# A change to a kernel

A Trainium2 kernel in raw Bass. Each change is traced through the code before it is run; then its result is given, and at the end why.

## The inputs

From the reference program:

~~~python
D_MODEL = 1024
BATCH = 1
SEQ = 512
DEPTH = 2
CHUNK = 64
Q_BLOCK = 128
N_HEADS = 8
QK_NOPE_DIM = 128
QK_ROPE_DIM = 64
V_HEAD_DIM = 128
Q_LORA_RANK = 512
KV_LORA_RANK = 256
ROPE_THETA = 10000.0
MAX_POS_OFFSET = 16384
CONV_WIDTH = 3
D_FF = ((8 * D_MODEL // 3 + 255) // 256) * 256
RMS_EPS = 1e-6
N_MLA_LAYERS = (DEPTH + 1) // 2
N_CONV_LAYERS = DEPTH // 2
MLA_IN_DIM = Q_LORA_RANK + KV_LORA_RANK + QK_ROPE_DIM
kernel_name = "hybrid_mla_shortconv_swiglu_trunk"
_drawn_inputs = setup_inputs
def setup_inputs(seed: int = 0) -> dict:
    key = jax.random.key(seed)
    ks = jax.random.split(key, 24)
    def w(k, shape, fan_in):
        return jax.random.normal(k, shape, jnp.float32) * (fan_in ** -0.5)
    def gain(k, shape):
        return 1.0 + 0.05 * jax.random.normal(k, shape, jnp.float32)
    x = jax.random.normal(ks[0], (BATCH, SEQ, D_MODEL), jnp.float32)
    offset = jax.random.randint(ks[1], (BATCH, 1), 0, MAX_POS_OFFSET, dtype=jnp.int32)
    positions = (offset + jnp.arange(SEQ, dtype=jnp.int32)[None, :]).astype(jnp.int32)
    L_a, L_b = N_MLA_LAYERS, N_CONV_LAYERS
    return {
        "x": x,
        "positions": positions,
        "mla_norm": gain(ks[2], (L_a, D_MODEL)),
        "mla_w_in": w(ks[3], (L_a, D_MODEL, MLA_IN_DIM), D_MODEL),
        "mla_g_cq": gain(ks[4], (L_a, Q_LORA_RANK)),
        "mla_g_ckv": gain(ks[5], (L_a, KV_LORA_RANK)),
        "mla_w_uq": w(ks[6], (L_a, Q_LORA_RANK, N_HEADS * (QK_NOPE_DIM + QK_ROPE_DIM)), Q_LORA_RANK),
        "mla_w_ukv": w(ks[7], (L_a, KV_LORA_RANK, N_HEADS * (QK_NOPE_DIM + V_HEAD_DIM)), KV_LORA_RANK),
        "mla_w_o": w(ks[8], (L_a, N_HEADS * V_HEAD_DIM, D_MODEL), N_HEADS * V_HEAD_DIM),
        "conv_norm": gain(ks[9], (L_b, D_MODEL)),
        "conv_w_in": w(ks[10], (L_b, D_MODEL, 3 * D_MODEL), D_MODEL),
        "conv_w": w(ks[11], (L_b, CONV_WIDTH, D_MODEL), CONV_WIDTH),
        "conv_w_out": w(ks[12], (L_b, D_MODEL, D_MODEL), D_MODEL),
        "ffn_norm": gain(ks[13], (DEPTH, D_MODEL)),
        "ffn_w_gate": w(ks[14], (DEPTH, D_MODEL, D_FF), D_MODEL),
        "ffn_w_up": w(ks[15], (DEPTH, D_MODEL, D_FF), D_MODEL),
        "ffn_w_down": w(ks[16], (DEPTH, D_FF, D_MODEL), D_FF),
        "final_norm": gain(ks[17], (D_MODEL,)),
    }
def setup_inputs(seed=0):
    import zlib
    import numpy as np
    out = dict(_drawn_inputs(seed))
    spreads = {}
    factors = {'mla_norm': 3.256,
     'mla_g_cq': 5.611,
     'mla_g_ckv': 3.639,
     'ffn_norm': 3.196,
     'conv_norm': 4.398}
    for name, (base, spread) in spreads.items():
        noise = np.random.default_rng([zlib.crc32(name.encode()), seed]).standard_normal(out[name].shape)
        drawn = base * np.exp(spread * noise) if base else spread * noise
        out[name] = __import__('jax').numpy.asarray(drawn.astype(out[name].dtype))
    for name, factor in factors.items():
        out[name] = (out[name] * factor).astype(out[name].dtype)
    return out
~~~

## The kernel

This version passes the check below. Parts that the changes do not touch are left out, as marked.

~~~python
from collections import Counter
from contextlib import ExitStack, contextmanager
import math
import numpy as np
import concourse.bass as bass
from concourse import mybir
F32 = mybir.dt.float32
F32R = mybir.dt.float32r
I32 = mybir.dt.int32
ALU = mybir.AluOpType
ACT = mybir.ActivationFunctionType
AX_X = mybir.AxisListType.X
ds = bass.ds
P = 128
SEQ = 512
TOK = SEQ // P
D = 1024
KD = D // P
HEADS, NOPE, ROPE, VDIM = 8, 128, 64, 128
QRANK, KVRANK = 512, 256
KQ, KKV = QRANK // P, KVRANK // P
D_FF = (8 * D // 3 + 255) // 256 * 256
KF = D_FF // P
CONV = 3
EPS = 1e-6
SCALE = 1.0 / math.sqrt(NOPE + ROPE)
HALF = ROPE // 2
SLOT = KD * 2 * P
PAIRS = HEADS // 2
DOWN_K = [range(0, 8), range(8, 16), range(16, KF)]
UQ_N = KQ * 2 * (NOPE + ROPE)
UKV_N = KKV * 2 * (NOPE + VDIM)
KR_N = KD * 2 * ROPE
DOWN_N = [len(ks) * 2 * P for ks in DOWN_K]
DOWN_AHEAD = (DOWN_N * 3)[2:8]
VEC_ROWS = [("mla_norm", KD), ("mla_g_cq", KQ), ("mla_g_ckv", KKV), ("ffn_norm0", KD), ("conv_norm", KD),
            ("ffn_norm1", KD), ("final_norm", KD), ("conv_w", CONV * KD)]
VEC = {}
for _name, _rows in VEC_ROWS:
    VEC[_name] = sum(r for _, r in VEC_ROWS[:len(VEC)])
N_VEC = sum(r for _, r in VEC_ROWS)
FREQ, SIGN, HALF_PI, HEAD_MASK = N_VEC, N_VEC + 1, N_VEC + 2, N_VEC + 3
N_COLS = N_VEC + 5
PT_STEP = 3 * P
QN, QR = 0, 2 * SEQ
KN = QR + SEQ
VV = KN + 2 * SEQ
PT = [VV + TOK * 2 * VDIM, VV + TOK * 2 * VDIM + TOK * PT_STEP + P]
OO = PT[1] + TOK * PT_STEP + P
CKV = OO + (HEADS - KKV) * SEQ
MASK_Q = OO + HEADS * SEQ
MASK_K = MASK_Q + P
assert MASK_K + P <= KF * SEQ
PI_BELOW = 3.1415925
ROUND = 1.5 * 2.0 ** 23
FIRST_K = 4
FIRST_N = FIRST_K * 2 * P
WARM_UP = 20
MASKED = -float(2.0 ** 93)
Q_BANKS, K_BANKS, V_BANKS, TURNED, HEAD_BANKS = (4, 5, 6), (1, 2), (4, 5), ((7, 0, 7, 0), (7, 0, 6, 0)), (3, 7)
W_O_BANKS, DOWN_BANKS, CONV_OUT_BANKS = ((4, 5), (2, 6)), ((4, 5), (6, 7)), ((0, 1), (2, 3))
ROUND_USES = dict(b0=6, b1=3, b2=3, b3=3, b4=2, b5=2, b6=2, b7=4)
PROB = [[h * 1280 + x for x in (0, 128, 384, 768)] for h in range(2)]
def two_pi_parts():
    rest, parts = 2 * math.pi, []
    for _ in range(2):
        exponent = math.floor(math.log2(rest))
        unit = 2.0 ** (exponent - 11)
        parts.append(math.floor(rest / unit) * unit)
        rest -= parts[-1]
    return parts + [rest]
class Tally:
    def __init__(self):
        self.base, self.here, self.per, self.i = Counter(), Counter(), {}, None
    def add(self, name, k=1):
        self.here[name] += k
        return self.now(name)
    def now(self, name):
        n = self.base[name] + self.here[name]
        per = self.per.get(name, 0)
        return n if self.i is None or not per else self.i * per + n
    @contextmanager
    def loop(self, engine, rounds, **per):
# ... lines 84 to 89 left out
        self.here, self.per, self.i = Counter(), {}, None
def wait(engine, semaphore, count):
    if not (isinstance(count, int) and count == 0):
        engine.wait_ge(semaphore, count)
def turned_view(t, h, qi):
    c0 = PT[h] + qi * P
    return t[:, c0:c0 + TOK * PT_STEP].rearrange("p (j c) -> p j c", j=TOK)[:, 0:qi + 1, 0:P]
def build(nc, xt, positions, vectors, weights_in, out):
    with ExitStack() as ctx:
        def sb(name, cols, dt=F32):
            return ctx.enter_context(nc.sbuf_tensor(name, [P, cols], dt))
        def sem(name):
            return ctx.enter_context(nc.semaphore(name))
        xT = sb("xT", KD * SEQ)
        a_hi, a_lo = sb("a_hi", KD * SEQ, F32R), sb("a_lo", KD * SEQ, F32R)
        mid_hi, mid_lo = sb("mid_hi", KF * SEQ, F32R), sb("mid_lo", KF * SEQ, F32R)
        raw = [sb(f"raw{s}", SLOT) for s in range(2)]
        w_hi = [sb(f"w_hi{s}", SLOT, F32R) for s in range(2)]
        w_lo = [sb(f"w_lo{s}", SLOT, F32R) for s in range(2)]
        work = sb("work", 6 * SEQ)
        cos, sin = sb("cos", SEQ), sb("sin", SEQ)
        rstd = sb("rstd", SEQ)
        acc = sb("acc", SEQ)
        sq = sb("sq", SEQ)
        ident, ones = sb("ident", P), sb("ones", P)
        vec = sb("vec", N_COLS)
        row_max, exp_bias, row_sum, row_inv = (sb(n, 8) for n in ("row_max", "exp_bias", "row_sum", "row_inv"))
        token_rms = sb("token_rms", TOK)
        query_scale = sb("query_scale", TOK)
        eps = sb("eps", 1)
        bank = [ctx.enter_context(nc.psum_tensor(f"bank{b}", [P, SEQ], F32)) for b in range(8)]
        A, MID = (a_hi, a_lo), (mid_hi, mid_lo)
        LATENT = tuple(t[:, CKV:CKV + KKV * SEQ] for t in MID)
        HEAD_OUT = tuple(t[:, OO:OO + HEADS * SEQ] for t in MID)
        def tile(t, m, n=SEQ):
            return t[:, m * SEQ:m * SEQ + n]
        x_squares = [acc[:, :]] + [tile(work, m) for m in range(6)] + [sq[:, :]]
        def gain(name, m):
            return vec[:, ds(m + VEC[name], 1)] if not isinstance(m, int) else vec[:, VEC[name] + m:VEC[name] + m + 1]
        SWAPPED = ((slice(0, ROPE), slice(ROPE, P)), (slice(ROPE, P), slice(0, ROPE)))
        def tap(t, m):
            return vec[:, VEC["conv_w"] + t * KD + m:VEC["conv_w"] + t * KD + m + 1]
        def turned_bank(h, qi):
            return bank[TURNED[h][qi]][:, 0:(qi + 1) * P].rearrange("p (j c) -> p j c", c=P)
        x_loaded = [sem(f"x_loaded{m}") for m in range(KD)]
        positions_loaded, vectors_loaded = sem("positions_loaded"), sem("vectors_loaded")
        raw_loaded = [sem(f"raw_loaded{s}") for s in range(2)]
        first_loaded, first_hi, first_split = (sem(n) for n in ("first_loaded", "first_hi", "first_split"))
        hi_split = [sem(f"hi_split{s}") for s in range(2)]
        w_split = [sem(f"w_split{s}") for s in range(2)]
        chunk_done = [sem(f"chunk_done{s}") for s in range(2)]
        drained = [sem(f"drained{b}") for b in range(8)]
        operand_ready = sem("operand_ready")
        hi_taken = sem("hi_taken")
        x_squared = sem("x_squared")
        squared = sem("squared")
        taps_started = sem("taps_started")
        x_squares_added = sem("x_squares_added")
        query_squares_added = sem("query_squares_added")
        squares_added = sem("squares_added")
        stat_summed = sem("stat_summed")
        latent_scaled = sem("latent_scaled")
        key_rotated = sem("key_rotated")
        key_rest, key_ready = sem("key_rest"), sem("key_ready")
# ... lines 154 to 156 left out
        rms_spread = sem("rms_spread")
        rms_done = sem("rms_done")
        silu_done = sem("silu_done")
        angles_ready, trig_done = sem("angles_ready"), sem("trig_done")
        masks_made, ones_made, ident_made = sem("masks_made"), sem("ones_made"), sem("ident_made")
# ... lines 162 to 176 left out
        def _(sp):
            T = Tally()
            def load_x(m):
                sp.dma_start(tile(xT, m), xt[m * P:(m + 1) * P, :]).then_inc(x_loaded[m], 16)
            def load(s, c, n=SLOT):
                wait(sp, w_split[s], T.add(f"slot{s}") - 1)
                sp.dma_start(raw[s][:, 0:n].rearrange("p (o n) -> p o n", o=1),
                             weights_in[ds(c, 1), :, 0:n].rearrange("o p n -> p o n")).then_inc(raw_loaded[s], 16)
            def loads(c0, rounds, sizes):
                per = len(sizes)
                with T.loop(sp, rounds, slot0=per // 2, slot1=per // 2) as i:
                    for k, n in enumerate(sizes):
                        load(k % 2, i * per + (c0 + k), n)
                return c0 + rounds * per
            sp.dma_start(vec[:, :], vectors).then_inc(vectors_loaded, 16)
            sp.dma_start(raw[0][:, 0:FIRST_N], weights_in[0, :, 0:FIRST_N]).then_inc(first_loaded, 16)
            load_x(0)
            load_x(1)
            T.add("slot0")
            sp.dma_start(raw[0][:, FIRST_N:], weights_in[0, :, FIRST_N:]).then_inc(raw_loaded[0], 16)
            for m in range(2, KD):
                load_x(m)
            for c, n in enumerate([SLOT, SLOT, SLOT, KR_N, UKV_N, UQ_N]):
                if c > 0:
                    load(c % 2, c, n)
            c = loads(6, PAIRS - 1, [UQ_N, UKV_N])
            c = loads(c, 2, [SLOT] * 2)
            for layer in range(2):
                c = loads(c, KF // 2, [SLOT] * 2)
                c = loads(c, 2, DOWN_N * 2)
                if layer == 0:
                    c = loads(c, 8, [SLOT] * 2)
            for m in range(KD):
                sp.wait_ge(y_ready, m + 1)
                sp.dma_start(out[m * P:(m + 1) * P, :], tile(xT, m)).then_inc(out_stored, 16)
            sp.wait_ge(out_stored, 16 * KD)
        @block.gpsimd
        def _(pool):
            pool.dma_start(sin[:, :].bitcast(I32), positions.partition_broadcast(P)).then_inc(positions_loaded, 16)
            n = [0]
            def do(instruction):
                instruction.then_inc(own, 1)
                n[0] += 1
                pool.wait_ge(own, n[0])
            for m in range(1, KD):
                pool.wait_ge(x_squared, m + 1)
                add = pool.tensor_tensor(acc[:, :], acc[:, :], x_squares[m], ALU.add)
                if m < KD - 1:
                    do(add)
                else:
                    add.then_inc(x_squares_added, 1)
            do(pool.memset(ident[:, :], 0.0))
            pool.affine_select(out=ident[:, :], in_=ident[:, :], compare_op=ALU.not_equal, fill=1.0, base=0,
                               pattern=[[-1, P]], channel_multiplier=1).then_inc(ident_made, 1)
            for m in range(1, KQ):
                pool.wait_ge(squared, KKV + m + 1)
                if m > 1:
                    pool.wait_ge(query_squares_added, m - 1)
                pool.tensor_tensor(acc[:, :], acc[:, :], sq[:, :], ALU.add).then_inc(query_squares_added, 1)
            key, turned_key, part = tile(work, 0), tile(work, 1), tile(work, 2)
            pool.wait_ge(trig_done, 3)
            pool.wait_ge(drained[0], 2)
            do(pool.tensor_tensor(turned_key, key, cos[:, :], ALU.mult))
            for to, of in SWAPPED:
                do(pool.tensor_tensor(part[to, :], key[of, :], sin[of, :], ALU.mult))
            pool.tensor_tensor(turned_key, turned_key, part, ALU.add).then_inc(key_rotated, 1)
            def split(s, n=SLOT):
                pool.wait_ge(hi_split[s], T.add(f"slot{s}"))
                pool.tensor_tensor(w_lo[s][:, 0:n], raw[s][:, 0:n], w_hi[s][:, 0:n], ALU.subtract).then_inc(w_split[s], 1)
            T = Tally()
            T.add("slot0", 3)
            T.add("slot1", 3)
            split(0, UQ_N)
            with T.loop(pool, PAIRS - 1, slot0=1, slot1=1):
# ... lines 251 to 254 left out
        def _(pe):
            T = Tally()
            def open_bank(b):
                wait(pe, drained[b], T.add(f"b{b}") - 1)
            def taken(b):
                pe.wait_ge(drained[b], T.now(f"b{b}"))
            def product(o, lhs, rhs, start, stop):
                pe.matmul(o, lhs[0], rhs[0], start=start, stop=False, skip_group_check=True)
                pe.matmul(o, lhs[0], rhs[1], start=False, stop=False, skip_group_check=True)
                return pe.matmul(o, lhs[1], rhs[0], start=False, stop=stop, skip_group_check=True)
            def slot(s, c0):
                return w_hi[s][:, c0:c0 + P], w_lo[s][:, c0:c0 + P]
            def operand(buf, k):
                return tile(buf[0], k), tile(buf[1], k)
            def chunk(s, banks, buf, ks=range(KD), first=True, last=True, ready=None, n0=0):
                pe.wait_ge(w_split[s], T.add(f"slot{s}"))
                if first:
                    for b in banks:
                        open_bank(b)
                k_tiles(s, banks, buf, ks, first, last, ready, n0).then_inc(chunk_done[s], 1)
            def k_tiles(s, banks, buf, ks, first, last, ready=None, n0=0):
                for n, k in enumerate(ks):
                    if ready is not None:
                        pe.wait_ge(operand_ready, ready + k + 1)
                    for m, b in enumerate(banks):
                        mm = product(bank[b][:, :], slot(s, ((n0 + n) * len(banks) + m) * P), operand(buf, k),
                                     first and n == 0, last and n == len(ks) - 1)
                return mm
            def stat(b, tiles):
                if tiles:
                    pe.wait_ge(squares_added, T.add("added", tiles))
                open_bank(b)
                pe.matmul(bank[b][:, :], ones[:, :], acc[:, :], start=True, stop=True).then_inc(stat_summed, 1)
            def token_stat(b):
                open_bank(b)
                for j in range(TOK):
                    mm = pe.matmul(bank[b][:, j:j + 1], acc[:, j * P:(j + 1) * P], ones[:, 0:1], start=True, stop=True)
                mm.then_inc(stat_summed, 1)
            def spread(b, diagonals):
                open_bank(b)
                for j in range(TOK):
                    pe.wait_ge(token_scales, T.add("scales"))
                    mm = pe.matmul(bank[b][:, j * P:(j + 1) * P], ones[:, :], diagonals[:, j * P:(j + 1) * P], start=True, stop=True)
                mm.then_inc(rms_spread, 1)
            pe.wait_ge(ones_made, 1)
            for _ in range(WARM_UP):
                pe.matmul(bank[7][:, 0:P], ones[:, :], ones[:, :], start=True, stop=True)
            pe.wait_ge(first_split, 1)
            k_tiles(0, [0, 1], A, range(FIRST_K), True, False, 0)
            chunk(0, [0, 1], A, range(FIRST_K, KD), False, True, 0, n0=FIRST_K)
            T.add("b0")
            T.add("b1")
            pe.wait_ge(x_squares_added, 1)
            stat(7, 0)
            chunk(1, [2, 3], A)
            pe.wait_ge(w_split[0], T.add("slot0"))
            open_bank(4)
            open_bank(5)
            k_tiles(0, [4, 5], A, range(KD // 2), True, False)
            pe.wait_ge(squares_added, T.add("added", KKV - 1))
            token_stat(6)
            k_tiles(0, [4, 5], A, range(KD // 2, KD), False, True, n0=KD // 2).then_inc(chunk_done[0], 1)
            spread(7, sq)
            chunk(1, [0], A)
            made = KD
            def key(s, h):
# ... lines 321 to 324 left out
                if h == 1:
                    mm.then_inc(keys_done, 1)
            def query(s, m, ready=None):
                b = Q_BANKS[m]
                open_bank(b)
                for k in range(KQ):
                    if ready is not None:
                        pe.wait_ge(operand_ready, ready + k + 1)
                    mm = product(bank[b][:, :], slot(s, (k * 3 + m) * P), operand(A, k), k == 0, k == KQ - 1)
                if m == 2:
                    mm.then_inc(rotary_done, 1)
                if m == 1:
                    mm.then_inc(chunk_done[s], 1)
# ... lines 338 to 347 left out
            def scores():
                queries = [T.now("b4") - 1, T.now("b5") - 1]
                pe.wait_ge(rope_ready, T.add("rope"))
                for h in range(2):
# ... lines 352 to 355 left out
                    for qi in range(TOK):
                        L = (qi + 1) * P
# ... lines 358 to 454 left out
            def ffn(made):
                chunk(0, [0, 1], A, ready=made)
                stat(4, KD)
                chunk(1, [2, 3], A)
                with T.loop(pe, KF // 2 - 1, slot0=1, slot1=1, b0=1, b1=1, b2=1, b3=1):
                    chunk(0, [0, 1], A)
                    chunk(1, [2, 3], A)
                made += KD
                with T.loop(pe, 2, slot0=3, slot1=3, b4=1, b5=1, b6=1, b7=1):
                    for c in range(6):
                        banks, ks = DOWN_BANKS[c // 3], DOWN_K[c % 3]
                        if c % 3 < 2:
                            chunk(c % 2, banks, MID, ks, c % 3 == 0, False, ready=made if c < 3 else None)
                        else:
                            pe.wait_ge(w_split[c % 2], T.add(f"slot{c % 2}"))
                            for m, b in enumerate(banks):
                                for n, k in enumerate(ks):
                                    if c < 3 and m == 0:
                                        pe.wait_ge(operand_ready, made + k + 1)
                                    mm = product(bank[b][:, :], slot(c % 2, (n * 2 + m) * P), operand(MID, k), False, k == KF - 1)
                                mm.then_inc((tile_summed, chunk_done[c % 2])[m], 1)
                return made + KF
            made = ffn(made)
# ... lines 478 to 489 left out
            spread(1, work)
        @block.scalar
        def _(act):
            T = Tally()
            def split(s, n=SLOT):
                k = T.add(f"slot{s}")
                act.wait_ge(raw_loaded[s], k * 16)
                wait(act, chunk_done[s], k - 1)
                act.activation(w_hi[s][:, 0:n], raw[s][:, 0:n], ACT.Copy).then_inc(hi_split[s], 1)
            def rms(b, width):
                act.wait_ge(stat_summed, T.add("stat"))
                act.activation(bank[b][:, :], bank[b][:, :], ACT.Sqrt, bias=eps[:, 0:1], scale=1.0 / width).then_inc(rms_done, 1)
            def token_rms_of(b, width):
                act.wait_ge(stat_summed, T.add("stat"))
                act.activation(token_rms[:, :], bank[b][:, 0:TOK], ACT.Sqrt, bias=eps[:, 0:1], scale=1.0 / width).then_inc(drained[b], 1)
            def take(dst, src, scale=1.0):
                act.activation(dst, src, ACT.Copy, scale=scale).then_inc(hi_taken, 1)
            def square(src, dst, ring):
                if ring:
                    wait(act, squares_added, max(0, T.add("added") - ring))
                act.activation(dst, src, ACT.Square).then_inc(squared, 1)
            def banks_used(uses):
                for b, n in uses.items():
                    T.add(b, n)
            def square_drained(b, src, dst, ring):
                act.wait_ge(drained[b], T.add(f"b{b}"))
                square(src, dst, ring)
            def take_x(ms):
                for m in ms:
                    act.wait_ge(x_loaded[m], 16)
                    take(tile(a_hi, m), tile(xT, m), gain("mla_norm", m))
                    act.activation(x_squares[m], tile(xT, m), ACT.Square).then_inc(x_squared, 1)
            act.wait_ge(first_loaded, 16)
            act.activation(w_hi[0][:, 0:FIRST_N], raw[0][:, 0:FIRST_N], ACT.Copy).then_inc(first_hi, 1)
            act.wait_ge(vectors_loaded, 16)
            take_x(range(2))
            T.add("slot0")
            act.wait_ge(raw_loaded[0], 16)
            act.activation(w_hi[0][:, FIRST_N:], raw[0][:, FIRST_N:], ACT.Copy).then_inc(hi_split[0], 1)
            take_x(range(2, KD))
            split(1)
            act.wait_ge(ones_made, 1)
            rms(7, D)
            split(0)
            square_drained(0, tile(work, KQ), acc[:, :], 0)
            square_drained(1, tile(work, KQ + 1), sq[:, :], 1)
            split(1, KR_N)
            act.wait_ge(angles_ready, 1)
            act.activation(sin[:, :], cos[:, :], ACT.Sin, scale=vec[:, SIGN:SIGN + 1]).then_inc(trig_done, 1)
            act.activation(cos[:, :], cos[:, :], ACT.Abs).then_inc(trig_done, 1)
            act.wait_ge(trig_done, 2)
            act.activation(cos[:, :], cos[:, :], ACT.Sin, bias=vec[:, HALF_PI:HALF_PI + 1], scale=-1.0).then_inc(trig_done, 1)
            token_rms_of(6, KVRANK)
            square_drained(2, work[:, 0:SEQ], acc[:, :], 0)
            act.wait_ge(rms_spread, 1)
            square_drained(3, tile(work, 1), sq[:, :], 0)
            act.wait_ge(latent_scaled, 1)
            take(tile(LATENT[0], 0), tile(work, KQ))
            T.add("b7")
            act.wait_ge(drained[7], T.add("b7"))
            take(tile(LATENT[0], 1), tile(work, KQ + 1))
            split(0, UKV_N)
            for m in (2, 3):
                act.wait_ge(query_squares_added, m - 1)
                square_drained(2 + m, tile(work, m), sq[:, :], 0)
            split(1, UQ_N)
            act.wait_ge(chunk_done[1], T.now("slot1") - 1)
            for m in range(KQ):
                take(tile(a_hi, m), tile(work, m), gain("mla_g_cq", m))
            banks_used(dict(b0=1, b6=1))
            def keys():
                act.wait_ge(keys_done, T.add("keys"))
                for h, b in enumerate(K_BANKS):
                    take(tile(mid_hi[:, KN:], h), bank[b][:, :])
            def queries(s):
                act.wait_ge(chunk_done[s], T.now(f"slot{s}"))
                for h in range(2):
                    take(tile(mid_hi[:, QN:], h), bank[Q_BANKS[h]][:, :])
            def values(s):
                act.wait_ge(chunk_done[s], T.now(f"slot{s}"))
                for h, b in enumerate(V_BANKS):
                    take(tile(mid_hi[:, VV:], h), bank[b][:, :])
            def exps(h):
                for qi in range(TOK):
                    act.wait_ge(max_ready, T.add("max"))
                    k, L = h * TOK + qi, (qi + 1) * P
                    act.activation(work[:, PROB[h][qi]:PROB[h][qi] + L], bank[qi][:, 0:L], ACT.Exp, bias=exp_bias[:, k:k + 1],
                                   scale=query_scale[:, qi:qi + 1], accum_out=row_sum[:, k:k + 1]).then_inc(drained[qi], 1)
            def normalised(h):
                for qi in range(TOK):
                    act.wait_ge(inverse_ready, T.add("inverse"))
                    k, pr = h * TOK + qi, work[:, PROB[h][qi]:PROB[h][qi] + (qi + 1) * P]
                    act.activation(pr, pr, ACT.Copy, scale=row_inv[:, k:k + 1]).then_inc(probs_ready, 1)
            def turned(h, tiles):
                for qi in tiles:
                    act.wait_ge(probs_turned, T.add("turned"))
                    take(turned_view(mid_hi, h, qi), turned_bank(h, qi))
            def rotary_queries():
                act.wait_ge(rotated, T.add("rotated"))
                for h in range(2):
                    take(tile(MID[h][:, QR:], 0), tile(work, 5))
# ... lines 591 to 635 left out
            def silus():
                act.wait_ge(drained[1], T.add("b1"))
                for b in range(2):
                    act.activation(tile(work, 2 + b), tile(work, b), ACT.Silu).then_inc(silu_done, 1)
            def ffn(last):
                split(0)
                rms(4, D)
                silus()
                split(1)
                with T.loop(act, KF // 2 - 1, slot0=1, slot1=1, b1=1):
                    split(0)
                    silus()
                    split(1)
                banks_used(dict(b0=KF // 2, b2=KF // 2, b3=KF // 2, b4=1))
                residuals(DOWN_BANKS, 3, DOWN_AHEAD, last)
# ... lines 651 to 666 left out
        def _(v):
            T = Tally()
            def do(instruction):
                instruction.then_inc(step, 1)
                T.add("step")
            def settle():
                v.wait_ge(step, T.now("step"))
            def drain(b, instruction):
                instruction.then_inc(drained[b], 1)
                T.add(f"b{b}")
            def ready(instruction):
                instruction.then_inc(operand_ready, 1)
                T.add("operand")
            def all_ready():
                v.wait_ge(operand_ready, T.now("operand"))
            def landed(*banks):
                for b in banks:
                    v.wait_ge(drained[b], T.now(f"b{b}"))
            def done(s):
                v.wait_ge(chunk_done[s], T.now(f"slot{s}"))
            def split(s, n=SLOT):
                v.wait_ge(hi_split[s], T.add(f"slot{s}"))
                v.tensor_tensor(w_lo[s][:, 0:n], raw[s][:, 0:n], w_hi[s][:, 0:n], ALU.subtract).then_inc(w_split[s], 1)
            def at(t, m):
                return t[:, ds(m * SEQ, SEQ)]
            def normed(name, ms):
                for m in ms:
                    do(v.tensor_scalar(at(a_hi, m), at(xT, m), gain(name, m), None, ALU.mult))
# ... lines 695 to 698 left out
            def clear_acc():
                wait(v, squares_added, T.now("added"))
                do(v.memset(acc[:, :], 0.0))
                settle()
            def add_squares(buffers):
                for buf in buffers:
                    wait(v, squares_added, T.now("added"))
                    v.wait_ge(squared, T.add("squared"))
                    T.add("added")
                    v.tensor_tensor(acc[:, :], acc[:, :], buf, ALU.add).then_inc(squares_added, 1)
            def inverse_rms(b):
                v.wait_ge(rms_done, T.add("rms"))
                drain(b, v.reciprocal(rstd[:, :], bank[b][:, :]))
                landed(b)
            def scaled(m, b):
                drain(b, v.tensor_tensor(tile(work, m), bank[b][:, :], rstd[:, :], ALU.mult))
            def taken():
                v.wait_ge(hi_taken, T.add("taken"))
            def lo(dst, src, hi):
                return v.tensor_tensor(dst, src, hi, ALU.subtract)
            def rotate(dst, tmp, src, b=None):
                do(v.tensor_tensor(dst, src, cos[:, :], ALU.mult))
                for to, of in SWAPPED:
# ... lines 722 to 729 left out
                T.add("rotated")
            def diagonals(dst):
                do(v.reciprocal(query_scale[:, :], token_rms[:, :]))
                settle()
                for j in range(TOK):
                    v.tensor_scalar(dst[:, j * P:(j + 1) * P], ident[:, :], query_scale[:, j:j + 1], None, ALU.mult).then_inc(token_scales, 1)
            v.memset(eps[:, :], EPS)
            v.memset(ones[:, :], 1.0).then_inc(ones_made, 1)
            mask_q, mask_k = (mid_hi[:, c:c + P].bitcast(F32) for c in (MASK_Q, MASK_K))
            v.memset(mask_q[:, 0:P // 2], 1.0)
            v.memset(mask_q[:, P // 2:P], 0.0)
            v.memset(mask_k[:, 0:P // 2], 0.0)
            v.memset(mask_k[:, P // 2:P], MASKED).then_inc(masks_made, 1)
            v.wait_ge(vectors_loaded, 16)
            for m in range(KD):
                if m == 0:
                    v.wait_ge(first_hi, 1)
                    v.tensor_tensor(w_lo[0][:, 0:FIRST_N], raw[0][:, 0:FIRST_N], w_hi[0][:, 0:FIRST_N], ALU.subtract).then_inc(first_split, 1)
                taken()
                ready(v.scalar_tensor_tensor(tile(a_lo, m), tile(xT, m), gain("mla_norm", m), tile(a_hi, m).bitcast(F32),
                                             ALU.mult, ALU.subtract))
                if m == 2:
                    v.wait_ge(hi_split[0], T.add("slot0"))
                    v.tensor_tensor(w_lo[0][:, FIRST_N:], raw[0][:, FIRST_N:], w_hi[0][:, FIRST_N:], ALU.subtract).then_inc(w_split[0], 1)
            split(1)
            angle, turns = cos[:, :], sin[:, :]
            v.wait_ge(positions_loaded, 16)
            do(v.tensor_copy(angle, turns.bitcast(I32)))
            settle()
            do(v.tensor_scalar(angle, angle, vec[:, FREQ:FREQ + 1], None, ALU.mult))
            settle()
            for unit in (2048.0, 1.0):
                do(v.tensor_scalar(turns, angle, 1.0 / (2 * math.pi * unit), ROUND, ALU.mult, ALU.add))
                settle()
                do(v.tensor_scalar(turns, turns, ROUND, None, ALU.subtract))
                settle()
                for part in two_pi_parts():
                    do(v.scalar_tensor_tensor(angle, turns, -part * unit, angle, ALU.mult, ALU.add))
                    settle()
            v.tensor_scalar(angle, angle, PI_BELOW, -PI_BELOW, ALU.min, ALU.max).then_inc(angles_ready, 1)
            split(0)
            inverse_rms(7)
            scaled(4, 0)
            scaled(5, 1)
            T.add("squared")
            add_squares([sq[:, :]])
            done(1)
            scaled(0, 2)
            scaled(1, 3)
            v.wait_ge(ident_made, 1)
            v.wait_ge(drained[6], T.add("b6"))
            diagonals(sq)
            split(1, KR_N)
            v.wait_ge(rms_spread, 1)
            for t in range(KKV):
                c = tile(work, KQ + t)
                ins = v.scalar_tensor_tensor(c, c, gain("mla_g_ckv", t), bank[7][:, :], ALU.mult, ALU.mult)
                if t == 0:
                    ins.then_inc(latent_scaled, 1)
                else:
# ... lines 790 to 803 left out
            def keys():
                for h, b in enumerate(K_BANKS):
                    taken()
                    drain(b, lo(tile(mid_lo[:, KN:], h), bank[b][:, :], tile(mid_hi[:, KN:], h)))
            def queries():
                for h in range(2):
                    b = Q_BANKS[h]
                    taken()
                    drain(b, lo(tile(mid_lo[:, QN:], h), bank[b][:, :], tile(mid_hi[:, QN:], h)))
            def rotate_queries():
                v.wait_ge(rotary_done, T.add("rope"))
                rotate(tile(work, 5), sq[:, :], bank[Q_BANKS[2]][:, :], b=Q_BANKS[2])
# ... lines 816 to 828 left out
            def values():
                for h, b in enumerate(V_BANKS):
                    taken()
                    drain(b, lo(tile(mid_lo[:, VV:], h), bank[b][:, :], tile(mid_hi[:, VV:], h)))
# ... lines 833 to 840 left out
            def inverse_sums(h):
                for qi in range(TOK):
                    k = h * TOK + qi
                    v.wait_ge(drained[qi], T.add(f"b{qi}"))
                    v.reciprocal(row_inv[:, k:k + 1], row_sum[:, k:k + 1]).then_inc(inverse_ready, 1)
            def turned(h, tiles):
                for qi in tiles:
                    taken()
                    drain(TURNED[h][qi], lo(turned_view(mid_lo, h, qi), turned_bank(h, qi), turned_view(mid_hi, h, qi)))
# ... lines 850 to 864 left out
            def rotary_key():
                taken()
                lo(tile(work, 2), tile(work, 1), tile(a_hi, KQ + KKV)).then_inc(key_rest, 1)
# ... lines 868 to 900 left out
            def add_result(b, m):
                drain(b, v.tensor_tensor(at(xT, m), bank[b][:, :], at(xT, m), ALU.add))
            def next_operands(banks, ms, name):
                landed(*banks)
                if name:
                    normed(name, ms)
                add_squares([tile(work, 4), tile(work, 5)])
# ... lines 908 to 942 left out
            def ffn(name):
                ffn_round(0, first=True)
                with T.loop(v, KF // 2 - 1, slot0=1, slot1=1, b0=1, b1=1, b2=1, b3=1, step=4, silu=2, operand=2) as i:
                    ffn_round(i * 2 + 2)
                def down_round(m, last):
                    for c in range(6):
                        if c % 3 == 2:
                            pair = c // 3
                            banks, ms = DOWN_BANKS[pair], [m + (2 * pair + k) for k in range(2)]
                            v.wait_ge(tile_summed, T.add("summed"))
                            add_result(banks[0], ms[0])
                            done(c % 2)
                            add_result(banks[1], ms[1])
                            next_operands(banks, ms, name)
                        if not (last and c >= 4):
                            split(c % 2, DOWN_AHEAD[c])
                if name:
                    with T.loop(v, 2, slot0=3, slot1=3, summed=2, b4=1, b5=1, b6=1, b7=1, step=4, squared=4, added=4, operand=4) as i:
                        down_round(i * 4, False)
                else:
                    down_round(0, False)
                    down_round(4, True)
# ... lines 965 to 1008 left out
                inner_operands(m, 0)
                split(c % 2)
            conv_out()
            ffn(None)
            v.wait_ge(drained[0], T.add("b0"))
            diagonals(work)
            v.wait_ge(rms_spread, 2)
            for m in range(KD):
                v.scalar_tensor_tensor(tile(xT, m), tile(xT, m), gain("final_norm", m), bank[1][:, :], ALU.mult, ALU.mult).then_inc(y_ready, 1)
def columns(w, cols):
    return w.reshape(-1, P, w.shape[1])[:, :, cols].transpose(1, 0, 2).reshape(P, -1)
def weight_stream(w):
    def span(c0, n=2 * P):
        return list(range(c0, c0 + n))
# ... lines 1023 to 1028 left out
    def pair(weight, h, parts):
        return columns(weight, [c for at, n in parts for g in (h, h + 1) for c in span(g * sum(n for _, n in parts) + at, n)])
# ... lines 1031 to 1050 left out
def kernel(**inputs):
# ... lines 1052 to 1056 left out
    for c, chunk in enumerate(chunks):
# ... lines 1058 to 1060 left out
    freq = np.float32(1) / np.power(10000.0, np.arange(0, ROPE, 2) / ROPE).astype(np.float32)
    constants = np.stack([np.tile(freq, P // HALF), np.repeat([1, -1], P // 2), np.full(P, math.pi / 2),
                          np.tile(np.repeat([1, 0], HALF), 2), np.tile(np.repeat([0, 1], HALF), 2)])
    constants = constants.astype(np.float32)
    vectors = np.concatenate([r.reshape(-1, P) for r in rows] + [constants]).T
    arrays = {
        "xt": np.ascontiguousarray(w["x"][0].T),
        "positions": w["positions"],
        "vectors": np.ascontiguousarray(vectors),
        "weights_in": weights,
    }
    nc = bacc.Bacc("TRN2", target_bir_lowering=False, num_devices=1)
    args = {n: nc.dram_tensor(n, a.shape, mybir.dt.from_np(a.dtype), kind="ExternalInput").ap() for n, a in arrays.items()}
    out = nc.dram_tensor("out", (D, SEQ), F32, kind="ExternalOutput").ap()
# ... lines 1075 to 1078 left out
~~~

## The check

Each version is built for the chip and then run in the instruction-level simulator with its race detector on. The run must end, and the outputs must be finite and agree with the reference within bounds. A version can fail by a data race, a semaphore race, a deadlock, NaN or inf, wrong values, a read of memory that it has not written, or a refusal by the build. The simulator fills memory that was never written with NaN and refuses most reads of bytes that still belong to an earlier tile. The race detector takes semaphore waits and drains, with what follows from them, as order. Queue order serves between TensorE's matmuls and transposes, except in the row-tile case below; on another engine it does not order a compute instruction's write after an earlier compute instruction's read, whatever the distance. It also counts as data races, when nothing orders them, two engines on one PSUM bank and 32-partition quadrant, reads included; two matmuls from different row tiles of one tiling mode into one bank and quadrant; and two Pool instructions in which different Q7 cores both read or both write the same 16 partitions, the cores being counted from each operand's start partition. A wait on an engine's compute instruction covers its earlier compute instructions. Most reads of SBUF or PSUM bytes last written under another tensor's name are refused, padding included.

## Change 1, to the kernel above

~~~diff
--- before.py
+++ after.py
@@ -53,9 +53,8 @@
 assert MASK_K + P <= KF * SEQ
 PI_BELOW = 3.1415925
 ROUND = 1.5 * 2.0 ** 23
-FIRST_K = 4
-FIRST_N = FIRST_K * 2 * P
-WARM_UP = 20
+FIRST_PIECES = ((0, 0, 1), (0, 1, 4), (0, 4, KD), (1, 0, 4), (1, 4, KD))
+WARM_UP = 17
 MASKED = -float(2.0 ** 93)
 Q_BANKS, K_BANKS, V_BANKS, TURNED, HEAD_BANKS = (4, 5, 6), (1, 2), (4, 5), ((7, 0, 7, 0), (7, 0, 6, 0)), (3, 7)
 W_O_BANKS, DOWN_BANKS, CONV_OUT_BANKS = ((4, 5), (2, 6)), ((4, 5), (6, 7)), ((0, 1), (2, 3))
@@ -94,7 +93,7 @@
 def turned_view(t, h, qi):
     c0 = PT[h] + qi * P
     return t[:, c0:c0 + TOK * PT_STEP].rearrange("p (j c) -> p j c", j=TOK)[:, 0:qi + 1, 0:P]
-def build(nc, xt, positions, vectors, weights_in, out):
+def build(nc, x, xt, positions, vectors, weights_in, out):
     with ExitStack() as ctx:
         def sb(name, cols, dt=F32):
             return ctx.enter_context(nc.sbuf_tensor(name, [P, cols], dt))
@@ -115,6 +114,7 @@
         vec = sb("vec", N_COLS)
         row_max, exp_bias, row_sum, row_inv = (sb(n, 8) for n in ("row_max", "exp_bias", "row_sum", "row_inv"))
         token_rms = sb("token_rms", TOK)
+        token_sum = sb("token_sum", TOK + 1)
         query_scale = sb("query_scale", TOK)
         eps = sb("eps", 1)
         bank = [ctx.enter_context(nc.psum_tensor(f"bank{b}", [P, SEQ], F32)) for b in range(8)]
@@ -123,7 +123,11 @@
         HEAD_OUT = tuple(t[:, OO:OO + HEADS * SEQ] for t in MID)
         def tile(t, m, n=SEQ):
             return t[:, m * SEQ:m * SEQ + n]
-        x_squares = [acc[:, :]] + [tile(work, m) for m in range(6)] + [sq[:, :]]
+        x_tokens = [(work[:, j * D:(j + 1) * D], j, slice(0, D)) for j in range(TOK - 1)]
+        x_tokens += [(acc[:, :], TOK - 1, slice(0, SEQ)), (sq[:, :], TOK - 1, slice(SEQ, D))]
+        def piece(t, i):
+            s, k0, k1 = FIRST_PIECES[i]
+            return t[s][:, k0 * 2 * P:k1 * 2 * P]
         def gain(name, m):
             return vec[:, ds(m + VEC[name], 1)] if not isinstance(m, int) else vec[:, VEC[name] + m:VEC[name] + m + 1]
         SWAPPED = ((slice(0, ROPE), slice(ROPE, P)), (slice(ROPE, P), slice(0, ROPE)))
@@ -134,17 +138,20 @@
         x_loaded = [sem(f"x_loaded{m}") for m in range(KD)]
         positions_loaded, vectors_loaded = sem("positions_loaded"), sem("vectors_loaded")
         raw_loaded = [sem(f"raw_loaded{s}") for s in range(2)]
-        first_loaded, first_hi, first_split = (sem(n) for n in ("first_loaded", "first_hi", "first_split"))
+        piece_loaded = [sem(f"piece_loaded{i}") for i in range(len(FIRST_PIECES))]
+        piece_hi = sem("piece_hi")
+        piece_split = [sem(f"piece_split{i}") for i in range(len(FIRST_PIECES))]
+        tokens_loaded = [sem(f"tokens_loaded{i}") for i in range(TOK + 1)]
+        tokens_squared, tokens_summed = sem("tokens_squared"), sem("tokens_summed")
         hi_split = [sem(f"hi_split{s}") for s in range(2)]
         w_split = [sem(f"w_split{s}") for s in range(2)]
+        piece_split[2], piece_split[4] = w_split
         chunk_done = [sem(f"chunk_done{s}") for s in range(2)]
         drained = [sem(f"drained{b}") for b in range(8)]
         operand_ready = sem("operand_ready")
         hi_taken = sem("hi_taken")
-        x_squared = sem("x_squared")
         squared = sem("squared")
         taps_started = sem("taps_started")
-        x_squares_added = sem("x_squares_added")
         query_squares_added = sem("query_squares_added")
         squares_added = sem("squares_added")
         stat_summed = sem("stat_summed")
@@ -188,17 +195,27 @@
                     for k, n in enumerate(sizes):
                         load(k % 2, i * per + (c0 + k), n)
                 return c0 + rounds * per
+            def load_piece(i):
+                sl, k0, k1 = FIRST_PIECES[i]
+                sp.dma_start(piece(raw, i), weights_in[sl, :, k0 * 2 * P:k1 * 2 * P]).then_inc(piece_loaded[i], 16)
+            load_x(0)
             sp.dma_start(vec[:, :], vectors).then_inc(vectors_loaded, 16)
-            sp.dma_start(raw[0][:, 0:FIRST_N], weights_in[0, :, 0:FIRST_N]).then_inc(first_loaded, 16)
-            load_x(0)
+            load_piece(0)
             load_x(1)
+            load_piece(1)
+            load_x(2)
+            load_x(3)
+            load_piece(2)
+            for m in range(4, KD):
+                load_x(m)
+            load_piece(3)
+            load_piece(4)
+            for i, (to, j, cols) in enumerate(x_tokens):
+                sp.dma_start(to, x[j * P:(j + 1) * P, cols]).then_inc(tokens_loaded[i], 16)
             T.add("slot0")
-            sp.dma_start(raw[0][:, FIRST_N:], weights_in[0, :, FIRST_N:]).then_inc(raw_loaded[0], 16)
-            for m in range(2, KD):
-                load_x(m)
-            for c, n in enumerate([SLOT, SLOT, SLOT, KR_N, UKV_N, UQ_N]):
-                if c > 0:
-                    load(c % 2, c, n)
+            T.add("slot1")
+            for c, n in [(2, SLOT), (3, KR_N), (4, UKV_N), (5, UQ_N)]:
+                load(c % 2, c, n)
             c = loads(6, PAIRS - 1, [UQ_N, UKV_N])
             c = loads(c, 2, [SLOT] * 2)
             for layer in range(2):
@@ -218,13 +235,6 @@
                 instruction.then_inc(own, 1)
                 n[0] += 1
                 pool.wait_ge(own, n[0])
-            for m in range(1, KD):
-                pool.wait_ge(x_squared, m + 1)
-                add = pool.tensor_tensor(acc[:, :], acc[:, :], x_squares[m], ALU.add)
-                if m < KD - 1:
-                    do(add)
-                else:
-                    add.then_inc(x_squares_added, 1)
             do(pool.memset(ident[:, :], 0.0))
             pool.affine_select(out=ident[:, :], in_=ident[:, :], compare_op=ALU.not_equal, fill=1.0, base=0,
                                pattern=[[-1, P]], channel_multiplier=1).then_inc(ident_made, 1)
@@ -241,7 +251,7 @@
                 do(pool.tensor_tensor(part[to, :], key[of, :], sin[of, :], ALU.mult))
             pool.tensor_tensor(turned_key, turned_key, part, ALU.add).then_inc(key_rotated, 1)
             def split(s, n=SLOT):
-                pool.wait_ge(hi_split[s], T.add(f"slot{s}"))
+                pool.wait_ge(hi_split[s], T.add(f"slot{s}") - 1)
                 pool.tensor_tensor(w_lo[s][:, 0:n], raw[s][:, 0:n], w_hi[s][:, 0:n], ALU.subtract).then_inc(w_split[s], 1)
             T = Tally()
             T.add("slot0", 3)
@@ -299,14 +309,18 @@
             pe.wait_ge(ones_made, 1)
             for _ in range(WARM_UP):
                 pe.matmul(bank[7][:, 0:P], ones[:, :], ones[:, :], start=True, stop=True)
-            pe.wait_ge(first_split, 1)
-            k_tiles(0, [0, 1], A, range(FIRST_K), True, False, 0)
-            chunk(0, [0, 1], A, range(FIRST_K, KD), False, True, 0, n0=FIRST_K)
-            T.add("b0")
-            T.add("b1")
-            pe.wait_ge(x_squares_added, 1)
-            stat(7, 0)
-            chunk(1, [2, 3], A)
+            def first_chunk(s, banks, ready):
+                T.add(f"slot{s}")
+                for b in banks:
+                    open_bank(b)
+                for i, (at, k0, k1) in enumerate(FIRST_PIECES):
+                    if at == s:
+                        pe.wait_ge(piece_split[i], 1)
+                        mm = k_tiles(s, banks, A, range(k0, k1), k0 == 0, k1 == KD, ready, n0=k0)
+                mm.then_inc(chunk_done[s], 1)
+            first_chunk(0, [0, 1], 0)
+            first_chunk(1, [2, 3], None)
+            spread(7, sq)
             pe.wait_ge(w_split[0], T.add("slot0"))
             open_bank(4)
             open_bank(5)
@@ -493,8 +507,8 @@
             T = Tally()
             def split(s, n=SLOT):
                 k = T.add(f"slot{s}")
-                act.wait_ge(raw_loaded[s], k * 16)
-                wait(act, chunk_done[s], k - 1)
+                act.wait_ge(raw_loaded[s], (k - 1) * 16)
+                act.wait_ge(chunk_done[s], k - 1)
                 act.activation(w_hi[s][:, 0:n], raw[s][:, 0:n], ACT.Copy).then_inc(hi_split[s], 1)
             def rms(b, width):
                 act.wait_ge(stat_summed, T.add("stat"))
@@ -518,19 +532,31 @@
                 for m in ms:
                     act.wait_ge(x_loaded[m], 16)
                     take(tile(a_hi, m), tile(xT, m), gain("mla_norm", m))
-                    act.activation(x_squares[m], tile(xT, m), ACT.Square).then_inc(x_squared, 1)
-            act.wait_ge(first_loaded, 16)
-            act.activation(w_hi[0][:, 0:FIRST_N], raw[0][:, 0:FIRST_N], ACT.Copy).then_inc(first_hi, 1)
+            def first_split(i):
+                act.wait_ge(piece_loaded[i], 16)
+                act.activation(piece(w_hi, i), piece(raw, i), ACT.Copy).then_inc(piece_hi, 1)
             act.wait_ge(vectors_loaded, 16)
-            take_x(range(2))
+            take_x([0])
+            first_split(0)
+            take_x([1])
+            first_split(1)
+            take_x([2, 3])
+            first_split(2)
+            take_x(range(4, KD))
+            first_split(3)
+            first_split(4)
             T.add("slot0")
-            act.wait_ge(raw_loaded[0], 16)
-            act.activation(w_hi[0][:, FIRST_N:], raw[0][:, FIRST_N:], ACT.Copy).then_inc(hi_split[0], 1)
-            take_x(range(2, KD))
-            split(1)
-            act.wait_ge(ones_made, 1)
-            rms(7, D)
+            T.add("slot1")
+            for i, (tokens, j, _) in enumerate(x_tokens):
+                act.wait_ge(tokens_loaded[i], 16)
+                act.activation(tokens, tokens, ACT.Square, accum_out=token_sum[:, i:i + 1]).then_inc(tokens_squared, 1)
             split(0)
+            act.wait_ge(tokens_summed, 1)
+            act.activation(token_rms[:, :], token_sum[:, 0:TOK], ACT.Sqrt, bias=eps[:, 0:1], scale=1.0 / D).then_inc(rms_done, 1)
+            T.add("rms")
+            act.wait_ge(rms_spread, 1)
+            act.activation(rstd[:, :], bank[7][:, :], ACT.Copy).then_inc(drained[7], 1)
+            T.add("b7")
             square_drained(0, tile(work, KQ), acc[:, :], 0)
             square_drained(1, tile(work, KQ + 1), sq[:, :], 1)
             split(1, KR_N)
@@ -541,11 +567,10 @@
             act.activation(cos[:, :], cos[:, :], ACT.Sin, bias=vec[:, HALF_PI:HALF_PI + 1], scale=-1.0).then_inc(trig_done, 1)
             token_rms_of(6, KVRANK)
             square_drained(2, work[:, 0:SEQ], acc[:, :], 0)
-            act.wait_ge(rms_spread, 1)
+            act.wait_ge(rms_spread, 2)
             square_drained(3, tile(work, 1), sq[:, :], 0)
             act.wait_ge(latent_scaled, 1)
             take(tile(LATENT[0], 0), tile(work, KQ))
-            T.add("b7")
             act.wait_ge(drained[7], T.add("b7"))
             take(tile(LATENT[0], 1), tile(work, KQ + 1))
             split(0, UKV_N)
@@ -685,7 +710,7 @@
             def done(s):
                 v.wait_ge(chunk_done[s], T.now(f"slot{s}"))
             def split(s, n=SLOT):
-                v.wait_ge(hi_split[s], T.add(f"slot{s}"))
+                v.wait_ge(hi_split[s], T.add(f"slot{s}") - 1)
                 v.tensor_tensor(w_lo[s][:, 0:n], raw[s][:, 0:n], w_hi[s][:, 0:n], ALU.subtract).then_inc(w_split[s], 1)
             def at(t, m):
                 return t[:, ds(m * SEQ, SEQ)]
@@ -740,35 +765,50 @@
             v.memset(mask_q[:, P // 2:P], 0.0)
             v.memset(mask_k[:, 0:P // 2], 0.0)
             v.memset(mask_k[:, P // 2:P], MASKED).then_inc(masks_made, 1)
+            def first_split(i):
+                v.wait_ge(piece_hi, i + 1)
+                v.tensor_tensor(piece(w_lo, i), piece(raw, i), piece(w_hi, i), ALU.subtract).then_inc(piece_split[i], 1)
+            def x_rest(ms):
+                for m in ms:
+                    taken()
+                    ready(v.scalar_tensor_tensor(tile(a_lo, m), tile(xT, m), gain("mla_norm", m), tile(a_hi, m).bitcast(F32),
+                                                 ALU.mult, ALU.subtract))
             v.wait_ge(vectors_loaded, 16)
-            for m in range(KD):
-                if m == 0:
-                    v.wait_ge(first_hi, 1)
-                    v.tensor_tensor(w_lo[0][:, 0:FIRST_N], raw[0][:, 0:FIRST_N], w_hi[0][:, 0:FIRST_N], ALU.subtract).then_inc(first_split, 1)
-                taken()
-                ready(v.scalar_tensor_tensor(tile(a_lo, m), tile(xT, m), gain("mla_norm", m), tile(a_hi, m).bitcast(F32),
-                                             ALU.mult, ALU.subtract))
-                if m == 2:
-                    v.wait_ge(hi_split[0], T.add("slot0"))
-                    v.tensor_tensor(w_lo[0][:, FIRST_N:], raw[0][:, FIRST_N:], w_hi[0][:, FIRST_N:], ALU.subtract).then_inc(w_split[0], 1)
-            split(1)
+            x_rest([0])
+            first_split(0)
+            x_rest([1])
+            first_split(1)
+            x_rest([2, 3])
+            first_split(2)
+            x_rest(range(4, KD))
+            first_split(3)
+            first_split(4)
+            T.add("slot0")
+            T.add("slot1")
             angle, turns = cos[:, :], sin[:, :]
+            def less_turns(unit):
+                do(v.tensor_scalar(turns, angle, 1.0 / (2 * math.pi * unit), ROUND, ALU.mult, ALU.add))
+                settle()
+                do(v.tensor_scalar(turns, turns, ROUND, None, ALU.subtract))
+                settle()
+                for part in two_pi_parts():
+                    do(v.scalar_tensor_tensor(angle, turns, -part * unit, angle, ALU.mult, ALU.add))
+                    settle()
             v.wait_ge(positions_loaded, 16)
             do(v.tensor_copy(angle, turns.bitcast(I32)))
             settle()
             do(v.tensor_scalar(angle, angle, vec[:, FREQ:FREQ + 1], None, ALU.mult))
             settle()
-            for unit in (2048.0, 1.0):
-                do(v.tensor_scalar(turns, angle, 1.0 / (2 * math.pi * unit), ROUND, ALU.mult, ALU.add))
-                settle()
-                do(v.tensor_scalar(turns, turns, ROUND, None, ALU.subtract))
-                settle()
-                for part in two_pi_parts():
-                    do(v.scalar_tensor_tensor(angle, turns, -part * unit, angle, ALU.mult, ALU.add))
-                    settle()
+            less_turns(2048.0)
+            v.wait_ge(tokens_squared, TOK + 1)
+            v.tensor_tensor(token_sum[:, TOK - 1:TOK], token_sum[:, TOK - 1:TOK], token_sum[:, TOK:TOK + 1], ALU.add).then_inc(tokens_summed, 1)
+            split(0)
+            v.wait_ge(ident_made, 1)
+            v.wait_ge(rms_done, T.add("rms"))
+            diagonals(sq)
+            less_turns(1.0)
             v.tensor_scalar(angle, angle, PI_BELOW, -PI_BELOW, ALU.min, ALU.max).then_inc(angles_ready, 1)
-            split(0)
-            inverse_rms(7)
+            v.wait_ge(drained[7], T.add("b7"))
             scaled(4, 0)
             scaled(5, 1)
             T.add("squared")
@@ -776,11 +816,10 @@
             done(1)
             scaled(0, 2)
             scaled(1, 3)
-            v.wait_ge(ident_made, 1)
             v.wait_ge(drained[6], T.add("b6"))
             diagonals(sq)
             split(1, KR_N)
-            v.wait_ge(rms_spread, 1)
+            v.wait_ge(rms_spread, 2)
             for t in range(KKV):
                 c = tile(work, KQ + t)
                 ins = v.scalar_tensor_tensor(c, c, gain("mla_g_ckv", t), bank[7][:, :], ALU.mult, ALU.mult)
@@ -1012,7 +1051,7 @@
             ffn(None)
             v.wait_ge(drained[0], T.add("b0"))
             diagonals(work)
-            v.wait_ge(rms_spread, 2)
+            v.wait_ge(rms_spread, 3)
             for m in range(KD):
                 v.scalar_tensor_tensor(tile(xT, m), tile(xT, m), gain("final_norm", m), bank[1][:, :], ALU.mult, ALU.mult).then_inc(y_ready, 1)
 def columns(w, cols):
@@ -1064,6 +1103,7 @@
     constants = constants.astype(np.float32)
     vectors = np.concatenate([r.reshape(-1, P) for r in rows] + [constants]).T
     arrays = {
+        "x": w["x"][0],
         "xt": np.ascontiguousarray(w["x"][0].T),
         "positions": w["positions"],
         "vectors": np.ascontiguousarray(vectors),
~~~

### Trace

1. Hunks in order.
   - Constants: `FIRST_PIECES` replaces `FIRST_K`, and warm-up drops to 17.
   - `build` gains `x`; SBUF gains `token_sum` (5 columns).
   - `x_tokens` maps token rows onto `work`, `acc`, `sq`; `piece` slices a slot.
   - Semaphores: `piece_*` and `tokens_*` are added; `first_*`, `x_squared` and `x_squares_added` go.
   - SP: new load order.
   - Pool: the x-square adds go, and its `split` waits one less.
   - PE: `first_chunk`, and `spread(7, sq)` in place of `stat(7, 0)`.
   - ACT: pieces, token squares, `token_rms`, and a copy of bank 7 to `rstd`.
   - DVE: pieces, `x_rest`, the token sum, an early `diagonals(sq)`, split range reduction, `rms_spread` 2 and 3.
   - Host: array `x`.

2. Space, in bytes per partition.
   - xT 16384, a_hi and a_lo 32768, mid 2×45056 = 90112, six slots 49152, work 12288: 200704.
   - cos/sin 4096; rstd, acc, sq 6144; ident/ones 1024; vec 300; four small 128; token_rms, query_scale, eps 36: 212432.
   - `token_sum` adds 20, giving 212452 against about 208 KiB. Rounding each small tensor to 32 bytes gives 212544, still inside. Net, 13 more semaphores are taken.

3. Piece indices. `piece(t, i)` covers columns k0·256 to k1·256 of slot s: 0–256, 256–1024, 1024–2048 for slot 0; 0–1024, 1024–2048 for slot 1. The DRAM slice is the same. In `k_tiles`, `n0=k0` gives slot column (k0+n)·2·128, matching. `start` is true only at k=0 (`k0 == 0`, n = 0), and `last` only at k1 = 8. Banks 0 to 3 each hold one clean group.

4. Piece handshakes. ACT `first_split(i)` waits `piece_loaded[i]` 16 and increments `piece_hi`; DVE waits `piece_hi` i+1 and increments `piece_split[i]`. `piece_split[2], piece_split[4] = w_split` makes pieces 2 and 4 put `w_split[0]` and `w_split[1]` at 1. PE waits each piece at 1. SP `load(0, 2)` waits `w_split[0]` 1; that instruction covers DVE's earlier reads of raw[0] and, through `piece_hi`, ACT's. `load(1, 3)` is alike with slot 1.

5. Do the shifted counts agree? `raw_loaded[s]` and `hi_split[s]` now miss the first use. ACT `split(0)` has k = 2, waits `raw_loaded[0]` 16 and `chunk_done[0]` 1, and brings `hi_split[0]` to 1. DVE `split(0)` waits 2−1 = 1. Pool starts with 3 on each slot, so its first waits 4−1 = 3, the third post-start ACT split of slot 0 (chunks 2, 4, 6). Inside a loop the same minus one applies to the expression. `w_split` and `chunk_done` keep their old totals, so unmodified PE and SP waits stand. These are consistent.

6. x operands. ACT takes 0, 1, 2–3, 4–7, and DVE follows the same order, interleaved with pieces the same way. `hi_taken` reaches 8 and `operand_ready` 8. PE piece 0 needs operand 1 only, piece 1 needs 4, piece 2 needs 8. Could this cycle? ACT waits nothing from PE or DVE here, so no. The second `first_chunk` passes `None`, covered by the first having waited for 8.

7. Token loads. Work 0:3072 takes three rows of 1024; `acc` and `sq` take the halves of row block 3. These are first touches of those buffers, and ACT waits `tokens_loaded[i]` 16 before its in-place Square. Each `accum_out` fills `token_sum[:, i]`, so all five columns are written. DVE waits `tokens_squared` 5, adds column 4 into 3, and increments `tokens_summed`. ACT then reads columns 0:4. Column j on partition p is token 128j+p, which is what `diagonals` expects. The scale is 1/D.

8. The removed `act.wait_ge(ones_made, 1)` guarded `eps`. ACT's first read of `eps` is the new Sqrt, after `tokens_summed` from DVE, whose earlier memset of `eps` is covered.

9. First `diagonals(sq)`. DVE has waited `tokens_squared` 5, `ident_made` and `rms_done` 1, so ACT's accesses to `sq` are done and `token_rms` is written. PE `spread(7, sq)` waits `token_scales` 1 to 4; b7 becomes 1 with no drain needed; warm-up wrote the bank on the same PE queue. Output column 128j+t is the sum over k of ones·diag, the reciprocal rms. ACT waits `rms_spread` 1, copies bank 7 to `rstd`, and brings `drained[7]` to 1.

10. Are bank 7 and its counters right afterwards? DVE waits `drained[7]` 1 before `scaled(4, 0)`; this implies the PE spread, hence both first chunks, hence banks 0 to 3. PE's second spread has b7 = 2 and waits `drained[7]` 1, after ACT's read. The later ACT wait is 2, as before. The two increments of `drained[7]` are ordered: the second follows `rms_spread` 2. Part of that drain is in left-out lines, but its tally is unchanged.

11. Reuse hazards on one queue. The second `diagonals` rewrites `query_scale`, which the first four tensor_scalar instructions read. Does anything but queue order separate them? `less_turns(1.0)` between them calls `settle()` on later DVE instructions, covering those reads. `token_rms` is rewritten by ACT in `token_rms_of(6, ...)` after `rms_spread` 1, itself after DVE's settled reciprocal. ACT rewrites `sq` in `square_drained(1, ...)` after PE's reads, again by `rms_spread` 1. `acc` is rewritten after `drained[0]` 1, which follows DVE's wait for `tokens_squared` 5. `scaled(4..)` and `scaled(0..)` overwrite `work` behind that same wait.

12. Second `diagonals(sq)`: DVE's own read of `sq` in `add_squares` goes through `squares_added`, PE `token_stat(6)`, ACT's `drained[6]`, back to DVE. This closes.

13. Counts elsewhere. `stat_summed` loses PE's `stat(7, 0)` and ACT's `rms(7, D)` together; `token_rms_of(6)` waits 1 and gets it from `token_stat`. `rms_done` still sees one increment and DVE still tallies one. `rms_spread` now has three: waits 2, 2 and finally 3 match. DVE tallies slot0 = slot1 = 1 by hand, so `done(1)` waits `chunk_done[1]` 1. ACT's `T.add("rms")` meets no printed wait of ACT.

14. Cycle check. ACT `split(0)` needs SP load 2 and PE chunk 0; DVE's `split(0)` needs ACT; ACT's Sqrt needs `tokens_summed`, issued before DVE's `split(0)`. PE's spread needs DVE diagonals, which need Sqrt and ident. Pool makes ident without waiting for anyone now. No ring forms.

15. Pool. Its removed adds took the `x_squared` waits and the `x_squares_added` increment; PE's wait for the latter is gone too. Its later add on `acc` still follows `squared` 4, an ACT increment after the rewrite of `acc`. `do` counts from its own list, so `own` starts at 1 with the memset.

16. Range reduction: `less_turns` is the old body for 2048 and then 1; `sin` and `cos` are untouched between, and ACT waits `angles_ready`. Each step is settled. The host `x` has shape (512, 1024) and is listed first like the new parameter; how `kernel` hands it over is left out.

17. Weighing: no fault found. The riskiest access is the second write of `query_scale`, closed by `settle()` in `less_turns(1.0)`; next is `rstd` from ACT, closed by `v.wait_ge(drained[7], T.add("b7"))`. The forecast is a pass, with the remaining doubt in left-out lines.

Verdict before the run: it passes the check (chance of passing: 88 in 100).

### Result

The version passed the check.

## Why change 1 passed

A near version deadlocked:

~~~text
DeadlockException: Deadlock detected!
simulate(): machine quiescent with 45 timeline(s) still parked — deadlock:
  core 0 I-3262: parked on SemWait { wait: SyncWait { sync_type: semaphore, id: 158, ant_name: Some("rms_spread"), wait_mode: sem_ge_imm, wait_value: Some(1), wait_reg: None }, receive_overhead_ns: 8 }
  core 0 I-370: parked on SemWait { wait: SyncWait { sync_type: semaphore, id: 146, ant_name: Some("squared"), wait_mode: sem_ge_imm, wait_value: Some(4), wait_reg: None }, receive_overhead_ns: 35 }
[cut]
~~~

From that version to this one:

~~~diff
--- before.py
+++ after.py
@@ -252,5 +252,5 @@
             pool.tensor_tensor(turned_key, turned_key, part, ALU.add).then_inc(key_rotated, 1)
             def split(s, n=SLOT):
-                pool.wait_ge(hi_split[s], T.add(f"slot{s}"))
+                pool.wait_ge(hi_split[s], T.add(f"slot{s}") - 1)
                 pool.tensor_tensor(w_lo[s][:, 0:n], raw[s][:, 0:n], w_hi[s][:, 0:n], ALU.subtract).then_inc(w_split[s], 1)
             T = Tally()
@@ -711,5 +711,5 @@
                 v.wait_ge(chunk_done[s], T.now(f"slot{s}"))
             def split(s, n=SLOT):
-                v.wait_ge(hi_split[s], T.add(f"slot{s}"))
+                v.wait_ge(hi_split[s], T.add(f"slot{s}") - 1)
                 v.tensor_tensor(w_lo[s][:, 0:n], raw[s][:, 0:n], w_hi[s][:, 0:n], ALU.subtract).then_inc(w_split[s], 1)
             def at(t, m):
~~~

`FIRST_PIECES` gives chunks 0 and 1 their own semaphore, `piece_hi`, so ACT's first `split(0)` brings `hi_split[0]` only to 1. DVE has already tallied slot 0 by hand, so `T.add` in its `split(0)` returns 2. `v.wait_ge(hi_split[s], T.add(f"slot{s}") - 1)` turns that into a wait for 1, which ACT meets. `w_split` keeps its full counts, because pieces 2 and 4 increment it.

The near version waits for 2. The increment that would give 2 is ACT's `split(0, UKV_N)`, which stands behind `act.wait_ge(rms_spread, 1)`. PE's `spread(7, sq)` needs `token_scales` from DVE's `diagonals(sq)`, which comes after that same DVE `split(0)`. This is a ring of ACT, DVE and PE.

The message shows an instruction parked on `rms_spread` 1, which only that ACT line waits for, and one parked on `squared` 4, which fits Pool's `KKV + m + 1` at m = 1. DVE's own wait lies in the cut part, so it is likely rather than shown. Pool's `- 1` corrects the same offset (3 increments for chunks 2, 4 and 6), but the near run stops before reaching it.

The deciding rule comes from the code: a wait must count only the increments its semaphore still receives.

On a chip. No chip run of this version is shown, and a pass in the simulator leaves that open.

The trace in hindsight. The forecast was right. Step 5 decided it: it recounted `hi_split[0]` as 1 against DVE's 2−1 and Pool's 4−1 = 3. Step 14 added that ACT's Sqrt needs `tokens_summed`, issued before DVE's `split(0)`, and that no ring forms. The recount agrees on 212452 bytes, 13 net semaphores, and three `rms_spread` increments. The pass settles for the simulator the doubts on `query_scale`, `rstd` and bank 7. Steps 10 and 16 touched left-out lines and said so. Step 17 named `query_scale` as the riskiest place, while the near run shows the `hi_split` offset to be a place where a slip hangs the kernel.

To carry over. When the first uses of a ring are moved to semaphores of their own, recount every waiter of the old semaphore on every engine, and keep hand-set tallies apart from the increments it still receives.
